# A change to a kernel

A Trainium2 kernel in raw Bass. Each change is traced through the code before it is run; then its result is given, and at the end why.

## The inputs

From the reference program:

~~~python
D_MODEL = 1024
BATCH = 1
SEQ = 1024
DEPTH = 1
GRID_W = 64
CTX_LEN = 256
HY_WIDTH = 512
HY_ORDER = 2
HY_COLS = (HY_ORDER + 1) * HY_WIDTH
S5_WIDTH = 512
S5_GROUP = 16
S5_GROUPS = S5_WIDTH // S5_GROUP
S5_STATE = 64
MIX_WIDTH = HY_WIDTH + S5_WIDTH
IN_COLS = HY_COLS + S5_WIDTH
SHORT_CONV = 3
POS_EMB_DIM = 33
FILTER_WIDTH = 64
FILTER_OUT = HY_ORDER * 2 * HY_WIDTH
DECAY_FAST = 0.3
DECAY_SLOW = 1.5
DECAY_TARGET = 1e-2
N_EXPERTS = 16
EXPERT_FF = 2816
CAPACITY_FACTOR = 2
N_MOD = 6
NORM_EPS = 1e-6
kernel_name = "hybrid_hyena_s5_ec_dit_block"
~~~

The reference program's inputs, by name, type and shape:

~~~text
x: float32 [1, 1024, 1024]
c: float32 [1, 1024]
ctx: float32 [1, 256, 1024]
c_ctx: float32 [1024]
mod_w: float32 [1, 1024, 6144]
mod_b: float32 [1, 6144]
norm1_g: float32 [1, 1024]
norm2_g: float32 [1, 1024]
w_in: float32 [1, 1024, 2048]
w_out: float32 [1, 1024, 1024]
conv_w: float32 [1, 3, 1536]
conv_b: float32 [1, 1536]
hy_w1: float32 [1, 33, 64]
hy_b1: float32 [1, 64]
hy_freq: float32 [1, 2, 64]
hy_w2: float32 [1, 64, 64]
hy_b2: float32 [1, 64]
hy_w3: float32 [1, 64, 2048]
hy_b3: float32 [1, 2048]
hy_bias: float32 [1, 2, 512]
s5_lam_re: float32 [1, 2, 32, 64]
s5_lam_im: float32 [1, 2, 32, 64]
s5_log_step: float32 [1, 2, 32]
s5_b_re: float32 [1, 2, 32, 64, 16]
s5_b_im: float32 [1, 2, 32, 64, 16]
s5_c_re: float32 [1, 2, 32, 16, 64]
s5_c_im: float32 [1, 2, 32, 16, 64]
s5_d: float32 [1, 512]
s5_glu_w: float32 [1, 512, 512]
s5_glu_b: float32 [1, 512]
router_w: float32 [1, 1024, 16]
ex_w_gate: float32 [1, 16, 1024, 2816]
ex_w_up: float32 [1, 16, 1024, 2816]
ex_w_down: float32 [1, 16, 2816, 1024]
final_g: float32 [1024]
~~~

## The kernel

This version passes the check below. Parts that the changes do not touch are left out, as marked.

~~~python
import math
from contextlib import ExitStack
import concourse.bass as bass
import numpy as np
from concourse import mybir
F32 = mybir.dt.float32
F32R = mybir.dt.float32r
I32 = mybir.dt.int32
U32 = mybir.dt.uint32
ALU = mybir.AluOpType
ACT = mybir.ActivationFunctionType
AX = mybir.AxisListType
P = 128
D = 1024
SEQ = 1024
CTX = 256
TOK = CTX + SEQ
KD = D // P
GRID = 64
HY = 512
HQ = HY // P
S5W = 512
NG, NP, NH = 32, 64, 16
PAIRS = NG // 2
T = 8
CH = TOK // T
CCH = CTX // T
XCH = SEQ // T
EPS = 1e-6
# ... lines 30 to 35 left out
NEXP = 2 * (T + 1)
LAGS = (2 * T - 1) * NH
ROWS = {"c": (0, 8), "c_ctx": (8, 8), "norm1": (16, 8), "conv": (24, 36), "conv_b": (60, 12),
        "d": (72, 4), "glu_b": (76, 4), "mod_b": (80, 16)}
NROWS = 96
def shape_constants():
# ... lines 42 to 55 left out
    inv = [fn(a).T / SEQ for a in (even, odd) for fn in (np.cos, np.sin)]
    out["dft_inverse"] = np.ascontiguousarray(np.stack([tiles(m) for m in inv])).astype(np.float32)
# ... lines 58 to 65 left out
    steps = np.concatenate([np.arange(T + 1), np.arange(T, -1, -1), np.arange(CH)])
# ... lines 67 to 69 left out
class Links:
    def __init__(self, eng, sem):
        self.eng, self.sem, self.n = eng, sem, 0
    def __call__(self, ins):
        self.n += 1
        ins.then_inc(self.sem, 1)
        self.eng.wait_ge(self.sem, self.n)
def bcast(ap, shape):
    return ap.unsqueeze(len(shape) - 1).to_broadcast(shape)
class Core:
    def __init__(self, nc, ctx, ins, consts, out):
        self.nc, self.ctx, self.i, self.c, self.out = nc, ctx, ins, consts, out
        self.base = -(-nc.sbuf_base // 32) * 32
        self.arena = ctx.enter_context(nc.sbuf_tensor("arena", [P, 206 * 256], F32))
        self.ps = ctx.enter_context(nc.psum_tensor("psum", [P, 8, 512], F32))
        a = self.arena
        kb = 256
        def at(first, n, start=0):
            return a[:, int((start + first) * kb):int((start + first) * kb) + int(n * kb)]
# ... lines 89 to 96 stand in the diff
        self.tmp = at(152, 24)
        self.bc = at(176, 20).rearrange("p (b n) -> p b n", b=5)
        small = at(196, 8)
        self.cols = small[:, 0:NROWS]
        self.mod_cols = small[:, 96:128].rearrange("p (j w) -> p j w", w=2)
        self.ident = small[:, 128:256]
        self.ones = small[:, 256:384]
        self.rstd = small[:, 384:400]
        self.inv_col = small[:, 400:404]
        self.scale1 = small[:, 404:420].rearrange("p (w k) -> p w k", w=2)
        self.gate_t = small[:, 420:436]
        self.idx_t = small[:, 436:452].bitcast(I32)
        self.idx_now = small[:, 452:453].bitcast(U32)
        self.inv_row = small[:, 512:1024]
        self.small = small
        self.extra = small[:, 1024:2048]
        s5p = at(204, 2)
        self.steps = s5p[:, 0:NEXP + CH]
# ... lines 115 to 120 left out
        self.mod_d = dram("scratch_mod", 4, D)
        self.z_u = nc.dram_tensor("scratch_u", (S5W, T, CH), F32).ap()
        self.z_y = nc.dram_tensor("scratch_y", (S5W, T, XCH), F32).ap()
        self.h2 = nc.dram_tensor("scratch_h2", (SEQ, D), F32).ap()
        self.moe = nc.dram_tensor("scratch_moe", (SEQ, D), F32).ap()
        self.stage_sems = []
    def over(self, name, first, n, dtype=F32R):
        return self.nc.alloc_sbuf_tensor_at(name, [P, n * 256], dtype, offset=self.base + first * 1024)[:, :]
    def sem(self, name):
        self.stage_sems.append(self.nc.alloc_semaphore(name=name))
        return self.stage_sems[-1]
# ... lines 132 to 136 left out
def prepare(k):
    nc, ps = k.nc, k.ps
    NC = 2 * PAIRS
    QA = 4
    NU, NSLOT = 24, 3
    tt, ts, stt = nc.vector.tensor_tensor, nc.vector.tensor_scalar, nc.vector.scalar_tensor_tensor
    sd = k.greg.rearrange("p (w j c) -> p w j c", w=2, j=8)
# ... lines 144 to 148 left out
    half = k.at(64, 4).rearrange("p (w c) -> p w c", w=2)
# ... lines 150 to 156 left out
    silu_c = k.at(136, 1).rearrange("p (k m) -> p k m", k=KD)
# ... lines 158 to 182 left out
    loaded, ready, turned, silu, colsd, hload, hmm, hready, sine, sload, rload, spread, sturned, bturned, brawd, ctd, bbd = (
        k.sem("a_" + n) for n in ("rows", "const", "turned", "silu", "cols", "hload", "hmm", "hready", "sine", "sload", "rload", "spread",
                                  "sturned", "bturned", "braw", "ct", "bbar"))
    used, ev, tr, rowput, kload, kmm, kf, absd, summed, asum, accd, amm, afree, sdr, own, pown, hybin = (
        k.sem("a_" + n) for n in ("used", "ev", "tr", "rowput", "kload", "kmm", "kf", "abs", "summed", "asum", "acc", "amm", "afree", "sd", "own", "pown", "hyb"))
    aready, adone, cn, otd, epd, bdd, str_, lmm, sev, put_in, put_out, put_lw = (
        k.sem("s_" + n) for n in ("aready", "adone", "cneg", "ot", "ep", "bd", "tr", "lmm", "ev", "put_in", "put_out", "put_lw"))
    dmm, cp, done = (k.sem("d_" + n) for n in ("mm", "cp", "done"))
    wgot = [k.sem(f"a_w{s}") for s in range(NSLOT)]
    biasin = [k.sem(f"a_bias{s}") for s in range(2)]
    dgot = [k.sem(f"d_got{s}") for s in range(2)]
    sput = [k.sem(f"d_put{s}") for s in range(2)]
    row_banks = (6, 0)
    def table(eng, link, out, q, d, cre, cim, first, sign, s0, s1):
        cols = slice(d * PAIRS + QA * q, d * PAIRS + QA * q + QA)
# ... lines 198 to 211 left out
    with nc.Block() as block:
        @block.sync
        def _(sp):
# ... lines 215 to 217 left out
            def unit(u):
# ... lines 219 to 221 left out
                sp.dma_start(wbuf[:, u % NSLOT], wmod[:, kk, c4 * 2 * D:(c4 + 1) * 2 * D]).then_inc(wgot[u % NSLOT], 16)
            def bias(c4):
                if c4 == 1:
                    sp.wait_ge(ready, 9)
                else:
                    sp.wait_ge(tr, 1)
# ... lines 228 to 230 left out
            def row_out(c4):
                sp.wait_ge(ev, c4 + 1)
# ... lines 233 to 242 left out
            def hyb(order):
                sp.wait_ge(absd, 8 * order + 7)
                sp.dma_start(fb[0:1, 0, 0, :], k.i["hy_bias"][0, order:order + 1, :]).then_inc(hybin, 16)
# ... lines 246 to 253 left out
            sp.dma_start(k.ident, k.c["identity"]).then_inc(loaded, 16)
# ... lines 255 to 556 left out
        def _(dve):
# ... lines 558 to 564 left out
            def kernel_rows(order, j):
# ... lines 566 to 576 left out
                tt(sd[:, 1, j, :], bw, fw, ALU.subtract).then_inc(kf, 1)
            def add_bias_tap(order):
                dve.wait_ge(amm, order + 1)
                dve.wait_ge(hybin, 16 * (order + 1))
                dve.wait_ge(kf, 8 * order + 8)
# ... lines 582 to 584 left out
                if order == 0:
                    nc.vector.reciprocal(k.inv_row, ps[:, 6, :]).then_inc(afree, 1)
                else:
                    nc.vector.reciprocal(k.inv_col, ps[:, 7, 0:HQ]).then_inc(afree, 1)
            def mod_row(c4):
# ... lines 590 to 592 left out
                tt(r, ps[:, 4, :], r, ALU.add).then_inc(ev, 1)
            def combine(g, pos):
# ... lines 595 to 600 left out
                if pair == 0:
                    tt(o[:, 2, :], b, h, ALU.subtract).then_inc(done, 1)
                else:
                    tt(o[:, 3, :], h, b, ALU.subtract).then_inc(done, 1)
# ... lines 605 to 610 left out
            def diagonals(q):
# ... lines 612 to 615 left out
                for w in range(2):
                    p = slice(NP * w, NP * w + NP)
                    for r in range(2):
                        src = bbar[p, r].rearrange("p (d a) h -> p d a h", d=2)[:, :, QA * q:QA * q + QA, :]
# ... lines 620 to 630 left out
            def steps1():
# ... lines 632 to 634 left out
                ts(w0, tau, float(T), None, ALU.mult).then_inc(aready, 1)
# ... lines 636 to 670 left out
            def modulation_columns():
                dve.wait_ge(tr, 1)
                r = ROWS["mod_b"][0]
                z = ps[:, 3, :].rearrange("p (b g r) -> p g b r", b=4, g=4)[:, :, :, 0:2]
                link(tt(k.mod_cols.rearrange("p (g b) w -> p g b w", g=4), z, bcast(k.cols[:, r:r + 16].rearrange("p (g b) -> p g b", g=4), [P, 4, 4, 2]), ALU.add))
                r = ROWS["norm1"][0]
                for w in range(2):
                    last = nc.vector.scalar_tensor_tensor(k.scale1[:, w, :], k.mod_cols[:, 8:16, w], 1.0, k.cols[:, r:r + 8], ALU.add, ALU.mult)
# ... lines 679 to 681 left out
            nc.vector.tensor_copy(k.cols, ps[:, 0, 0:NROWS]).then_inc(colsd, 1)
# ... lines 683 to 726 left out
            mod_row(2)
            states_table(2, 0)
            add_bias_tap(1)
            combine(4, 0)
            states_table(2, 1)
            combine(4, 1)
            diagonals(2)
            combine(5, 0)
            combine(5, 1)
            states_table(3, 0)
            combine(6, 0)
            states_table(3, 1)
            combine(6, 1)
            diagonals(3)
            combine(7, 0)
# ... lines 742 to 937 stand in the diff
    u = k.at(160, 16).rearrange("p (w c) -> p w c", w=8)
    mm, cp, own, done, inv, fin = k.sem(tag + "mm"), k.sem(tag + "cp"), k.sem(tag + "own"), k.sem(tag + "done"), k.sem(tag + "inv"), k.sem(tag + "fin")
    with nc.Block() as block:
        @block.sync
        def _(sp):
            for f in range(4):
                sp.dma_start(k.ring[:, f, :], k.c["dft_signal"][f].rearrange("p m k n -> p (m k n)")).then_inc(ring[f], 16)
                sp.dma_start(k.spec[:, :, f, :], k.spec_d[order, f].rearrange("p (a c) -> p a c", a=4)).then_inc(sgot[f], 16)
            for i in range(4):
                sp.wait_ge(mm, i + 1)
                sp.dma_start(k.ring[:, i, :], k.c["dft_inverse"][i].rearrange("p k n -> p (k n)")).then_inc(ring[i], 16)
        @block.tensor
        def _(pe):
            for f in range(4):
                pe.wait_ge(ring[f], 16)
# ... lines 953 to 958 left out
                last.then_inc(mm, 1)
            pe.wait_ge(done, 4)
            for n in range(8):
                par, tile = divmod(n, 4)
# ... lines 963 to 967 left out
                for cs in range(2):
                    m = k.ring[:, 2 * par + cs, :].rearrange("p (k n) -> p k n", k=4)
                    for kk in range(4):
                        a, b = m[:, kk, :], g[:, 2 * par + cs, kk, :]
                        a, b = (a[:, tile * P:(tile + 1) * P], b) if order == 0 else (b[:, tile * P:(tile + 1) * P], a)
                        last = nc.tensor.matmul(ps[:, n % 4, :], a, b, start=cs + kk == 0, stop=cs == 1 and kk == 3)
                last.then_inc(inv, 1)
        @block.scalar
        def _(act):
            for f in range(4):
                act.wait_ge(mm, f + 1)
                if f >= 2:
                    act.wait_ge(done, f - 1)
                nc.scalar.activation(half[:, f % 2, 0, :], ps[:, 4 * (f % 2) + 1, :], ACT.Copy)
                nc.scalar.activation(half[:, f % 2, 1, :], ps[:, 4 * (f % 2) + 3, :], ACT.Copy).then_inc(cp, 1)
        @block.vector
        def _(dve):
            link = Links(dve, own)
            tt = nc.vector.tensor_tensor
            for f in range(4):
# ... lines 988 to 990 left out
                co, so = half[:, f % 2, 0, :], half[:, f % 2, 1, :]
                re, um, reb, umb = (u[:, i, :] for i in range(4))
                tt(re, ps[:, b, :], co, ALU.add)
                tt(umb, ps[:, b, :], co, ALU.subtract)
                tt(um, ps[:, b + 2, :], so, ALU.add)
                link(tt(reb, ps[:, b + 2, :], so, ALU.subtract))
                for bar, (a, m) in enumerate(((re, um), (reb, umb))):
                    kre, kim = k.spec[:, 2 * bar, f, :], k.spec[:, 2 * bar + 1, f, :]
                    t0, t1, t2, t3 = (u[:, 4 + i, :] for i in range(4))
                    tt(t0, a, kre, ALU.mult)
# ... lines 1001 to 1003 left out
                    tt(a, t0, t1, ALU.add)
                    link(tt(m, t2, t3, ALU.subtract))
# ... lines 1006 to 1008 left out
                tt(g[:, 3, f, :], um, reb, ALU.subtract).then_inc(done, 1)
                dve.wait_ge(done, f + 1)
            for n in range(8):
                par, tile = divmod(n, 4)
                dve.wait_ge(inv, n + 1)
                if order == 0:
                    tt(k.v[:, n, :], ps[:, n % 4, :], k.x1[:, n, :], ALU.mult).then_inc(fin, 1)
# ... lines 1016 to 1018 left out
def s5(k):
    nc, ps = k.nc, k.ps
    NQ, A = 4, 4
# ... lines 1022 to 1029 left out
    smm, sev, angs, angc, sins, own, omm, oev, llgot, scand, std = (k.sem("q_" + n) for n in names)
    norm2 = k.at(164, 4)
    bgot = k.sem("q_rows")
    ugot, tgot, ogot, yput = ([k.sem(f"q_{n}{b}") for b in range(2)] for n in ("u", "in", "out", "put"))
    with nc.Block() as block:
        @block.sync
        def _(sp):
            src = k.z_u.rearrange("(g h) s j -> s h g j", h=NH)
            lsrc = k.s5_local.rearrange("a (w h) n -> w h a n", w=2)
            dst = k.z_y.rearrange("(g h) t j -> t h g j", h=NH)
            def load(q):
                b = q % 2
                sp.dma_start(et[b].rearrange("p r d a n -> p (r d a n)"), k.s5_in[q]).then_inc(tgot[b], 16)
                for s in range(T):
                    sp.dma_start(uc[b][NH * s:NH * s + NH, :, :], src[s, :, C * q:C * q + C, :]).then_inc(ugot[b], 16)
# ... lines 1045 to 1047 left out
            for w in range(2):
                for s in range(T):
                    sp.dma_start(ll[NH * s:NH * s + NH, :, w, :], lsrc[w, :, :, (T - 1 - s) * NH:(T - 1 - s) * NH + P]).then_inc(llgot, 16)
            for n, row in enumerate((k.G1, k.SH2, k.A2, k.G2)):
                sp.dma_start(k.bc[:, row, :], k.mod_d[n:n + 1, :].to_broadcast([P, D])).then_inc(bgot, 16)
            sp.dma_start(norm2, k.i["norm2_g"].to_broadcast([P, D])).then_inc(bgot, 16)
            sp.dma_start(k.bc[:, k.FG, :], k.i["final_g"].rearrange("(a n) -> a n", a=1).to_broadcast([P, D])).then_inc(bgot, 16)
# ... lines 1055 to 1061 left out
            for b in range(2):
                sp.wait_ge(yput[b], 16 * T * 2)
        @block.tensor
        def _(pe):
            def states(q):
                b = q % 2
                pe.wait_ge(tgot[b], 16 * (q // 2 + 1))
                pe.wait_ge(ugot[b], 16 * T * (q // 2 + 1))
# ... lines 1070 to 1085 left out
            def outputs(q):
                b = q % 2
                pe.wait_ge(ogot[b], 16 * (q // 2 + 1))
                if q == 0:
                    pe.wait_ge(llgot, 16 * 2 * T)
# ... lines 1091 to 1109 left out
        def _(act):
            def angles(q):
                cos, sin = arrays[q % 2][0:2]
                act.wait_ge(angs, q + 1)
                nc.scalar.activation(sin, sin, ACT.Sin, scale=TURN).then_inc(sins, 1)
# ... lines 1115 to 1137 left out
        def _(dve):
            link = Links(dve, own)
            tt, ts = nc.vector.tensor_tensor, nc.vector.tensor_scalar
            def angles(q):
# ... lines 1142 to 1145 left out
                for d in range(2):
                    cols = slice(d * PAIRS + A * q, d * PAIRS + A * q + A)
# ... lines 1148 to 1154 left out
            def factors(q):
                dec = arrays[q % 2][2]
                for d in range(2):
                    cols = slice(d * PAIRS + A * q, d * PAIRS + A * q + A)
# ... lines 1159 to 1186 left out
def glu_and_out(k):
    nc, ps = k.nc, k.ps
# ... lines 1189 to 1199 left out
    xhi, xlo, yhi, ylo, whi, wlo = (k.sem("g_" + n) for n in ("xhi", "xlo", "yhi", "ylo", "whi", "wlo"))
    loaded, pre, gel, mm, sig, fin, got, omm, own, xg, wgot, gwgot = (k.sem("g_" + n) for n in ("load", "pre", "gelu", "mm", "sig", "fin", "got", "omm", "own", "x", "w", "gw"))
    with nc.Block() as block:
        @block.sync
        def _(sp):
            sp.dma_start(yl, k.z_y.rearrange("(q p) t j -> p q (t j)", p=P)).then_inc(loaded, 16)
            for q in range(4):
                sp.dma_start(ul[:, q, :].rearrange("p (t j) -> p t j", t=T), k.z_u[q * P:(q + 1) * P, :, CCH:CH]).then_inc(loaded, 16)
            sp.dma_start(gw, k.i["s5_glu_w"].rearrange("l (q p) n -> p (l q) n", p=P)).then_inc(gwgot, 16)
            sp.dma_start(wo, k.i["w_out"].rearrange("l (q p) n -> p (l q) n", p=P)).then_inc(wgot, 16)
            sp.dma_start(x2, k.i["x"].rearrange("b (m p) n -> p (b m) n", p=P)).then_inc(xg, 16)
# ... lines 1211 to 1265 left out
        def _(pool):
            for kk in range(KD):
                pool.wait_ge(whi, kk + 1)
                nc.gpsimd.tensor_tensor(w_low[kk], wo[:, kk, :], w_high[kk].bitcast(F32), ALU.subtract).then_inc(wlo, 1)
# ... lines 1270 to 1300 left out
def route(k):
    nc, ps = k.nc, k.ps
# ... lines 1303 to 1305 left out
    sq = k.at(116, 4)
# ... lines 1307 to 1316 left out
    loaded, ss, mean, rt, hh, own, tr, tev, lmm, ex, atr, own3, ftr, exd = (k.sem("r_" + n) for n in ("load", "ss", "mean", "sqrt", "h2", "own", "tr", "tev", "lmm", "exp", "atr", "own3", "ftr", "exd"))
# ... lines 1318 to 1321 left out
        def _(sp):
            sp.dma_start(rw, k.i["router_w"].rearrange("l (k p) e -> p (l k) e", p=P)).then_inc(loaded, 16)
            for m in range(8):
                sp.wait_ge(hh, m + 1)
                sp.dma_start(k.h2[m * P:(m + 1) * P, :], h2[:, m % 3, :]).then_inc(put[m % 3], 16)
            sp.dma_start(k.moe.rearrange("(m p) n -> p m n", p=P), x2).then_inc(spilled, 16)
            for n in range(k.weights.NS):
                k.weights.load(sp, 0, n)
            for s in range(3):
                sp.wait_ge(put[s], 16 * len(range(s, 8, 3)))
            sp.wait_ge(spilled, 16)
        @block.scalar
        def _(act):
            for m in range(8):
                if m:
                    act.wait_ge(ss, m)
                nc.scalar.activation(sq, x2[:, m, :], ACT.Square, accum_out=k.rstd[:, m:m + 1]).then_inc(ss, 1)
            act.wait_ge(mean, 1)
            nc.scalar.activation(k.rstd[:, 0:8], k.rstd[:, 0:8], ACT.Sqrt).then_inc(rt, 1)
            for m in range(8):
                act.wait_ge(tr, m + 1)
                if m >= 2:
                    act.wait_ge(lmm, m - 1)
                nc.scalar.activation(h2t[:, m % 2, :], ps[:, 2 * (m % 2):2 * (m % 2) + 2, :].rearrange("p b n -> p (b n)"), ACT.Copy).then_inc(tev, 1)
            act.wait_ge(ex, 1)
            nc.scalar.activation(lg, lg, ACT.Exp).then_inc(exd, 1)
# ... lines 1348 to 1353 left out
        def _(pe):
            pe.wait_ge(loaded, 16)
            for m in range(8):
                pe.wait_ge(hh, m + 1)
                if m >= 2:
                    pe.wait_ge(tev, m - 1)
                for kk in range(KD):
                    last = nc.tensor.transpose(ps[:, 2 * (m % 2) + kk // 4, (kk % 4) * P:(kk % 4 + 1) * P], h2[:, m % 3, kk * P:(kk + 1) * P], k.ident)
                last.then_inc(tr, 1)
                if m:
                    logits(pe, m - 1)
            logits(pe, 7)
            pe.wait_ge(ex, 2)
            for m in range(4):
                last = nc.tensor.transpose(ps[0:NR, 5, m * P:(m + 1) * P], lg[:, 2 * m:2 * m + 2, :].rearrange("p h e -> p (h e)"), k.ident)
            last.then_inc(atr, 1)
            pe.wait_ge(ex, 3)
            for n, list_ in enumerate((vals, vrev, idf, irev)):
                last = nc.tensor.transpose(ps[:, 4, n * NR:(n + 1) * NR], list_, k.ident[0:NR, 0:NR])
            last.then_inc(ftr, 1)
# ... lines 1374 to 1420 left out
class Weights:
# ... lines 1422 to 1424 left out
    KH = KD // 2
    NS, NHI = 6, 3
# ... lines 1427 to 1429 left out
    def __init__(self, k):
        assert self.UNITS % self.NS == 0 and self.UNITS % self.NHI == 0
        self.raw = [k.over(f"w_raw{s}", 16 * s, 16, F32) for s in range(self.NS)]
        self.got = [k.ctx.enter_context(k.nc.semaphore(f"e_got{s}")) for s in range(self.NS)]
# ... lines 1434 to 1437 left out
    def load(self, eng, e, n):
        s, w = n % self.NS, self.elements(n)
        if n < self.DOWN:
            f0, cols = self.chunks[n // 4]
            k0 = self.KH * (n % 2)
            src = self.gate_up[n % 4 // 2][0, bass.ds(e, 1), :, k0:k0 + self.KH, f0:f0 + cols].rearrange("e p k f -> p (e k) f")
            dst = self.raw[s][:, 0:w].rearrange("p (k f) -> p k f", k=self.KH)
        else:
            d = n - self.DOWN
            src = self.down[d][0, bass.ds(e, 1)].rearrange("e p f n -> p (e f) n")
            dst = self.raw[s][:, 0:w].rearrange("p (f n) -> p f n", f=self.tiles[d])
        eng.dma_start(dst, src).then_inc(self.got[s], 16)
def experts(k):
    nc, ps = k.nc, k.ps
    wt = k.weights
    chunks, KH, NCW, FT, NS, NHI, UNITS, DOWN, tiles = wt.chunks, wt.KH, wt.NCW, wt.FT, wt.NS, wt.NHI, wt.UNITS, wt.DOWN, wt.tiles
    raw, got, elements = wt.raw, wt.got, wt.elements
# ... lines 1455 to 1477 left out
    def which(e):
        return bass.ds(e, 1)
    with nc.Block() as block:
        @block.sync
        def _(sp):
            def loads(e, first):
                for n in range(first, UNITS):
                    sp.wait_ge(used, multiplied(e, n - NS))
                    wt.load(sp, e, n)
            loads(0, NS)
            with sp.Fori(1, NE) as e:
                loads(e, 0)
        @block.gpsimd
        def _(pool):
            nc.gpsimd.memset(spare, 0.0).then_inc(spared, 1)
            nc.gpsimd.memset(zero, 0).then_inc(spared, 1)
            pool.wait_ge(spared, 2)
            nc.gpsimd.tensor_tensor(k.idx_now.bitcast(I32), k.idx_t[:, 0:1], zero, ALU.add).then_inc(idxr, 1)
            pool.wait_ge(idxr, 1)
            pool.indirect_dma_start(xe, None, k.h2, bass.IndirectOffsetOnAxis(ap=k.idx_now, axis=0)).then_inc(gat, 16)
            def tokens(e, last):
                if not last:
                    nc.gpsimd.tensor_tensor(idx_next.bitcast(I32), k.idx_t[:, bass.ds(e + 1, 1)], zero, ALU.add).then_inc(idxr, 1)
                    pool.wait_ge(idxr, 2 * e + 2)
                    pool.wait_ge(xtr, e + 1)
                    pool.wait_ge(spared, 2 * e + 2)
                    nc.gpsimd.tensor_tensor(spare, spare, spare, ALU.add).then_inc(spared, 1)
                    pool.indirect_dma_start(xe, None, k.h2, bass.IndirectOffsetOnAxis(ap=idx_next, axis=0)).then_inc(gat, 16)
                    pool.wait_ge(gat, e * 16 + 32)
                pool.wait_ge(yev, e + 2)
                if not last:
                    pool.wait_ge(spared, 2 * e + 3)
                    nc.gpsimd.tensor_tensor(spare, spare, spare, ALU.add).then_inc(spared, 1)
                pool.indirect_dma_start(k.moe, bass.IndirectOffsetOnAxis(ap=k.idx_now, axis=0), ye, None, compute_op=ALU.add).then_inc(put, 16)
                pool.wait_ge(put, e * 16 + 16)
                if not last:
                    nc.gpsimd.tensor_tensor(k.idx_now.bitcast(I32), idx_next.bitcast(I32), zero, ALU.add).then_inc(idxr, 1)
                    pool.wait_ge(idxr, 2 * e + 3)
            experts_of(pool, tokens)
        @block.tensor
        def _(pe):
# ... lines 1519 to 1523 left out
            def transpose_act(e, c):
# ... lines 1525 to 1527 left out
                for d in (2 * c, 2 * c + 1):
                    t = tiles[d]
                    cols = act_[:, 512 * (d % 2):512 * (d % 2) + P * t].rearrange("p (j i) -> p i j", i=t)
# ... lines 1531 to 1574 left out
        def _(act):
            def high_part(e, n):
                act.wait_ge(got[n % NS], e * (16 * UNITS // NS) + 16 * (n // NS + 1))
                act.wait_ge(used, multiplied(e, n - NHI))
                w = elements(n)
                nc.scalar.activation(high[n % NHI][:, 0:w], raw[n % NS][:, 0:w], ACT.Copy).then_inc(hi_done, 1)
# ... lines 1581 to 1606 left out
        def _(dve):
            def low_part(e, n):
                dve.wait_ge(hi_done, e * UNITS + n + 1)
                w = elements(n)
                nc.vector.tensor_tensor(low[n % NS][:, 0:w], raw[n % NS][:, 0:w], high[n % NHI][:, 0:w].bitcast(F32), ALU.subtract).then_inc(lo_done, 1)
# ... lines 1612 to 1640 left out
def finish(k):
# ... lines 1642 to 1644 left out
    sq = k.at(32, 4)
    ss, mean, rt, put, own = (k.sem("z_" + n) for n in ("ss", "mean", "sqrt", "put", "own"))
    outd, got = k.sem("z_out"), [k.sem(f"z_load{m}") for m in range(8)]
    with nc.Block() as block:
        @block.sync
        def _(sp):
            for m in range(8):
                sp.dma_start(x2[:, m, :], k.moe[m * P:(m + 1) * P, :]).then_inc(got[m], 16)
            for m in range(8):
                sp.wait_ge(put, m + 1)
                sp.dma_start(k.out[0, m * P:(m + 1) * P, :], o[:, m, :]).then_inc(outd, 16)
            sp.wait_ge(outd, 128)
        @block.scalar
        def _(act):
            for m in range(8):
                act.wait_ge(got[m], 16)
                if m:
                    act.wait_ge(rt, m)
                nc.scalar.activation(sq, x2[:, m, :], ACT.Square, accum_out=k.rstd[:, m:m + 1]).then_inc(ss, 1)
                act.wait_ge(mean, m + 1)
                nc.scalar.activation(k.rstd[:, m:m + 1], k.rstd[:, m:m + 1], ACT.Sqrt).then_inc(rt, 1)
        @block.vector
        def _(dve):
            link = Links(dve, own)
            for m in range(8):
                r = k.rstd[:, m:m + 1]
                dve.wait_ge(ss, m + 1)
                nc.vector.tensor_scalar(r, r, 1.0 / D, EPS, ALU.mult, ALU.add).then_inc(mean, 1)
                dve.wait_ge(rt, m + 1)
                link(nc.vector.reciprocal(r, r))
                dve.wait_ge(got[m], 16)
                nc.vector.scalar_tensor_tensor(o[:, m, :], x2[:, m, :], r, k.bc[:, k.FG, :], ALU.mult, ALU.mult).then_inc(put, 1)
# ... lines 1677 to 1680 left out
        k.weights = Weights(k)
# ... lines 1682 to 1707 left out
~~~

## The check

Each version is built for the chip and then run in the instruction-level simulator with its race detector on. The run must end, and the outputs must be finite and agree with the reference within bounds. A version can fail by a data race, a semaphore race, a deadlock, NaN or inf, wrong values, a read of memory that it has not written, or a refusal by the build. The simulator fills memory that was never written with NaN and refuses most reads of bytes that still belong to an earlier tile.

## Change 1, to the kernel above

~~~diff
--- before.py
+++ after.py
@@ -89,8 +89,8 @@
         self.at = at
         self.greg = at(0, 32)
         self.x2t = at(32, 16).rearrange("p (q t) -> p q t", q=HQ)
-        self.v = at(48, 16).rearrange("p (j c) -> p j c", j=8)
-        self.x1 = at(64, 16).rearrange("p (j c) -> p j c", j=8)
+        self.v = at(176, 16).rearrange("p (j c) -> p j c", j=8)
+        self.x1 = at(0, 16).rearrange("p (j c) -> p j c", j=8)
         self.h_high, self.h_low = (self.over(f"h_{n}", 48 + 40 * i, 40).rearrange("p (k t) -> p k t", k=KD) for i, n in enumerate(("high", "low")))
         self.spec = at(88, 32).rearrange("p (a f c) -> p a f c", a=4, f=4)
         self.ring = at(120, 32).rearrange("p (s n) -> p s n", s=4)
@@ -742,196 +742,271 @@
             combine(7, 1)
 def projection(k):
     nc, ps = k.nc, k.ps
-    NT = TOK // P
-    xin = k.at(0, 12).rearrange("p (s n) -> p s n", s=3)
-    xn = k.at(12, 8).rearrange("p (s n) -> p s n", s=2)
-    sq = k.at(20, 4)
-    got, ss, own_v, own_s, norm, tr, ev, tdone = k.sem("p_x"), k.sem("p_ss"), k.sem("p_dve"), k.sem("p_act"), k.sem("p_norm"), k.sem("p_tr"), k.sem("p_ev"), k.sem("p_sqrt")
-    h = k.over("p_h", 24, 8, F32).rearrange("p (s k t) -> p s k t", s=2, k=KD)
-    hhi, hlo, inv = k.sem("p_hhi"), k.sem("p_hlo"), k.sem("p_inv")
-    got3 = [k.sem(f"p_x{s}") for s in range(3)]
+    NT, NCT, NX = TOK // P, 16, 5
+    order = [(0, 0), (1, 0), (2, 0), (0, 1), (1, 1), (2, 1)] + [(c, s) for c in range(3, NCT) for s in range(3 if c >= 12 else 2)]
+    last_unit = {c: max(i for i, (x, _) in enumerate(order) if x == c) for c in range(NCT)}
+    spans = [(CTX, 512), (CTX + 512, 512), (0, CTX)]
+    tiles_of = [4, 8, NT]
+    late = {0: [4], 1: [5], 2: [6, 7], 4: [8], 6: [9]}
+    turns = {i: i - 11 for i in range(11, 27)}
+    xin = k.at(176, 4 * NX).rearrange("p (s n) -> p s n", s=NX)
+    xn = k.at(32, 8).rearrange("p (s n) -> p s n", s=2)
+    h = k.over("p_h", 40, 8, F32).rearrange("p (s k t) -> p s k t", s=2, k=KD)
+    sq = k.at(164, 4)
+    ubuf = k.at(164, 12)[:, 0:2 * TOK].rearrange("p (s n) -> p s n", s=2)
+    z_t = k.greg.rearrange("p (q t) -> p q t", q=2 * HQ)
+    got = [k.sem(f"p_x{s}") for s in range(NX)]
+    ss, mean, root, inv, norm, tr, ev, hhi, hlo = (k.sem("p_" + n) for n in ("ss", "mean", "root", "inv", "norm", "tr", "ev", "hhi", "hlo"))
+    mm, mid, conv, own, whi, wlo, vtr, vev = (k.sem("p_" + n) for n in ("mm", "mid", "conv", "own", "whi", "wlo", "vtr", "vev"))
+    uout = [k.sem(f"p_uout{s}") for s in range(2)]
     w_in = k.i["w_in"].rearrange("l (k p) n -> p (l k) n", p=P)
-    NW, NWH = 3, 3
+    NW = 3
     wraw = [k.over(f"p_wraw{s}", 128 + 8 * s, 8, F32).rearrange("p (k n) -> p k n", k=KD) for s in range(NW)]
     wlow = [k.over(f"p_wlow{s}", 128 + 8 * s, 8).rearrange("p (k n) -> p k n", k=KD) for s in range(NW)]
-    whigh = [k.over(f"p_whigh{s}", 152 + 4 * s, 4).rearrange("p (k n) -> p k n", k=KD) for s in range(NWH)]
-    whi, wlo = k.sem("p_whi"), k.sem("p_wlo")
+    whigh = [k.over(f"p_whigh{s}", 152 + 4 * s, 4).rearrange("p (k n) -> p k n", k=KD) for s in range(NW)]
     wgot = [k.sem(f"p_w{s}") for s in range(NW)]
-    def load_weights(sp, g):
-        sp.dma_start(wraw[g % NW], w_in[:, :, g * 256:(g + 1) * 256]).then_inc(wgot[g % NW], 16)
+    def half(slots, c):
+        return slots[(c // 2) % NW][:, :, (c % 2) * P:(c % 2 + 1) * P]
+    def out_of(c):
+        return z_t[:, c, :] if c < 8 else k.x2t[:, c - 8, :]
+    def rstd(ch):
+        return k.rstd[:, 2 * ch:2 * ch + 2]
     with nc.Block() as block:
         @block.sync
         def _(sp):
-            for n in range(NT):
-                if n >= 3:
-                    sp.wait_ge(norm, n - 2)
-                src = k.i["ctx"][0, n * P:(n + 1) * P, :] if n < 2 else k.i["x"][0, (n - 2) * P:(n - 1) * P, :]
-                sp.dma_start(xin[:, n % 3, :], src).then_inc(got3[n % 3], 16)
-            for g in range(NW):
-                load_weights(sp, g)
-        @block.scalar
-        def _(act):
-            def high_tile(n):
-                act.wait_ge(ev, n + 1)
-                nc.scalar.activation(k.h_high[:, :, n * P:(n + 1) * P], h[:, n % 2], ACT.Copy).then_inc(hhi, 1)
-            for n in range(NT):
-                act.wait_ge(got3[n % 3], 16 * (n // 3 + 1))
-                if n:
-                    act.wait_ge(ss, n)
-                nc.scalar.activation(sq, xin[:, n % 3, :], ACT.Square, accum_out=k.rstd[:, n:n + 1]).then_inc(ss, 1)
-                act.wait_ge(own_v, 1 + n)
-                nc.scalar.activation(k.rstd[:, n:n + 1], k.rstd[:, n:n + 1], ACT.Sqrt).then_inc(tdone, 1)
-                act.wait_ge(inv, n + 1)
-                if n >= 2:
-                    act.wait_ge(tr, n - 1)
-                nc.scalar.activation(xn[:, n % 2, :], xin[:, n % 3, :], ACT.Copy, scale=k.rstd[:, n:n + 1]).then_inc(norm, 1)
-                if n:
-                    high_tile(n - 1)
-            high_tile(NT - 1)
-        def evacuate(dve, n):
-            dve.wait_ge(tr, n + 1)
-            if n >= 2:
-                dve.wait_ge(hhi, n - 1)
-                dve.wait_ge(hlo, n - 1)
-            w = 1 if n < 2 else 0
-            for kk in range(KD):
-                last = nc.vector.tensor_scalar(h[:, n % 2, kk], ps[:, 2 * (n % 2) + kk // 4, (kk % 4) * P:(kk % 4 + 1) * P],
-                                               k.scale1[:, w, kk:kk + 1], k.mod_cols[:, kk, w:w + 1], ALU.mult, ALU.add)
-            last.then_inc(ev, 1)
-        @block.gpsimd
-        def _(pool):
-            for n in range(NT):
-                t = slice(n * P, (n + 1) * P)
-                pool.wait_ge(hhi, n + 1)
-                nc.gpsimd.tensor_tensor(k.h_low[:, :, t], h[:, n % 2], k.h_high[:, :, t].bitcast(F32), ALU.subtract).then_inc(hlo, 1)
-        @block.vector
-        def _(dve):
-            link = Links(dve, own_v)
-            for n in range(NT):
-                dve.wait_ge(ss, n + 1)
-                r = k.rstd[:, n:n + 1]
-                link(nc.vector.tensor_scalar(r, r, 1.0 / D, EPS, ALU.mult, ALU.add))
-                dve.wait_ge(tdone, n + 1)
-                nc.vector.reciprocal(r, r).then_inc(inv, 1)
-                if n:
-                    evacuate(dve, n - 1)
-            evacuate(dve, NT - 1)
-        @block.tensor
-        def _(pe):
-            for n in range(NT):
-                pe.wait_ge(norm, n + 1)
-                if n >= 2:
-                    pe.wait_ge(ev, n - 1)
-                for kk in range(KD):
-                    last = nc.tensor.transpose(ps[:, 2 * (n % 2) + kk // 4, (kk % 4) * P:(kk % 4 + 1) * P], xn[:, n % 2, kk * P:(kk + 1) * P], k.ident)
-                last.then_inc(tr, 1)
-    z_t = k.greg.rearrange("p (q t) -> p q t", q=2 * HQ)
-    ubuf = k.at(164, 12)[:, 0:2 * TOK].rearrange("p (s n) -> p s n", s=2)
-    mm, mid, conv, uout, own2 = k.sem("p_mm"), k.sem("p_mid"), k.sem("p_conv"), [k.sem(f"p_uout{s}") for s in range(2)], k.sem("p_own2")
-    NCT = 16
-    def half(slots, c):
-        return slots[(c // 2) % NW][:, :, (c % 2) * P:(c % 2 + 1) * P]
-    with nc.Block() as block:
-        @block.sync
-        def _(sp):
-            for g in range(NW, NCT // 2):
-                sp.wait_ge(mm, 2 * (g - NW) + 2)
-                load_weights(sp, g)
+            def tokens(n):
+                if n >= NX:
+                    sp.wait_ge(norm, n - NX + 1)
+                src = k.i["x"][0, n * P:(n + 1) * P, :] if n < 8 else k.i["ctx"][0, (n - 8) * P:(n - 7) * P, :]
+                sp.dma_start(xin[:, n % NX, :], src).then_inc(got[n % NX], 16)
+            def weights(g):
+                if g >= NW:
+                    sp.wait_ge(mm, last_unit[2 * (g - NW) + 1] + 1)
+                sp.dma_start(wraw[g % NW], w_in[:, :, g * 256:(g + 1) * 256]).then_inc(wgot[g % NW], 16)
+            for n in range(4):
+                tokens(n)
+            weights(0)
+            for n in range(4, 6):
+                tokens(n)
+            weights(1)
+            for n in range(6, NT):
+                tokens(n)
+            for g in range(2, NCT // 2):
+                weights(g)
             for q in range(HQ):
-                sp.wait_ge(conv, 12 + q + 1)
+                sp.wait_ge(conv, last_unit[12 + q] + 1)
                 sp.dma_start(k.z_u[q * P:(q + 1) * P].rearrange("p s k -> p (s k)"), ubuf[:, q % 2, :]).then_inc(uout[q % 2], 16)
             sp.wait_ge(uout[0], 32)
             sp.wait_ge(uout[1], 32)
         @block.tensor
         def _(pe):
-            for c in range(NCT):
+            def turn_tokens(n):
+                pe.wait_ge(norm, n + 1)
+                if n >= 2:
+                    pe.wait_ge(ev, n - 1)
+                for kk in range(KD):
+                    last = nc.tensor.transpose(ps[:, 4 + 2 * (n % 2) + kk // 4, (kk % 4) * P:(kk % 4 + 1) * P], xn[:, n % 2, kk * P:(kk + 1) * P], k.ident)
+                last.then_inc(tr, 1)
+            def turn_channels(m):
+                which, j = divmod(m, 8)
+                pe.wait_ge(conv, last_unit[4 * which + 3] + 1)
+                if m < 4:
+                    pe.wait_ge(ev, NT)
+                else:
+                    pe.wait_ge(vev, m - 3)
+                for q in range(HQ):
+                    src = z_t[:, which * HQ + q, :].rearrange("p (t r) -> p r t", r=2)[:, j // 4, (j % 4) * P:(j % 4 + 1) * P]
+                    last = nc.tensor.transpose(ps[:, 4 + m % 4, q * P:(q + 1) * P], src, k.ident)
+                last.then_inc(vtr, 1)
+            def product(i):
+                c, s = order[i]
                 pe.wait_ge(wlo, c + 1)
-                if c >= 2:
-                    pe.wait_ge(conv, c - 1)
-                b0 = 4 * (c % 2)
-                spans = [(CTX, 512), (CTX + 512, 512)] + ([(0, CTX)] if c >= 12 else [])
-                for b, (t0, n) in enumerate(spans):
-                    for kk in range(KD):
-                        o, t = ps[:, b0 + b, 0:n], slice(t0, t0 + n)
-                        nc.tensor.matmul(o, whigh[c % NWH][:, kk], k.h_high[:, kk, t], start=kk == 0, stop=False)
-                        nc.tensor.matmul(o, whigh[c % NWH][:, kk], k.h_low[:, kk, t], start=False, stop=False)
-                        last = nc.tensor.matmul(o, half(wlow, c)[:, kk], k.h_high[:, kk, t], start=False, stop=kk == KD - 1)
+                pe.wait_ge(hlo, tiles_of[s])
+                if i >= 4:
+                    pe.wait_ge(conv, i - 3)
+                t0, n = spans[s]
+                o, t = ps[:, i % 4, 0:n], slice(t0, t0 + n)
+                for kk in range(KD):
+                    nc.tensor.matmul(o, whigh[c % NW][:, kk], k.h_high[:, kk, t], start=kk == 0, stop=False)
+                    nc.tensor.matmul(o, whigh[c % NW][:, kk], k.h_low[:, kk, t], start=False, stop=False)
+                    last = nc.tensor.matmul(o, half(wlow, c)[:, kk], k.h_high[:, kk, t], start=False, stop=kk == KD - 1)
                 last.then_inc(mm, 1)
-        def out_of(c):
-            if c < 8:
-                return z_t[:, c, :]
-            return k.x2t[:, c - 8, :]
+            for n in range(4):
+                turn_tokens(n)
+            for i in range(len(order)):
+                product(i)
+                for n in late.get(i, []):
+                    turn_tokens(n)
+                if i in turns:
+                    turn_channels(turns[i])
         @block.scalar
         def _(act):
+            def squares(ch):
+                for n in (2 * ch, 2 * ch + 1):
+                    act.wait_ge(got[n % NX], 16 * (n // NX + 1))
+                    if n:
+                        act.wait_ge(ss, n)
+                    nc.scalar.activation(sq, xin[:, n % NX, :], ACT.Square, accum_out=k.rstd[:, n:n + 1]).then_inc(ss, 1)
+            def roots(ch):
+                act.wait_ge(mean, ch + 1)
+                nc.scalar.activation(rstd(ch), rstd(ch), ACT.Sqrt).then_inc(root, 1)
+            def scaled(n):
+                act.wait_ge(inv, n // 2 + 1)
+                if n >= 2:
+                    act.wait_ge(tr, n - 1)
+                nc.scalar.activation(xn[:, n % 2, :], xin[:, n % NX, :], ACT.Copy, scale=k.rstd[:, n:n + 1]).then_inc(norm, 1)
+            def high_tile(n):
+                act.wait_ge(ev, n + 1)
+                t0 = CTX + n * P if n < 8 else (n - 8) * P
+                nc.scalar.activation(k.h_high[:, :, t0:t0 + P], h[:, n % 2], ACT.Copy).then_inc(hhi, 1)
             def high_part(c):
                 act.wait_ge(wgot[(c // 2) % NW], 16 * (c // 2 // NW + 1))
-                if c >= NWH:
-                    act.wait_ge(mm, c - NWH + 1)
-                nc.scalar.activation(whigh[c % NWH], half(wraw, c), ACT.Copy).then_inc(whi, 1)
+                if c >= NW:
+                    act.wait_ge(mm, last_unit[c - NW] + 1)
+                nc.scalar.activation(whigh[c % NW], half(wraw, c), ACT.Copy).then_inc(whi, 1)
+            def middle(i):
+                c, s = order[i]
+                act.wait_ge(mm, i + 1)
+                if c == 8 and s == 0:
+                    act.wait_ge(tr, NT)
+                    act.wait_ge(hlo, NT)
+                r0, rb = ROWS["conv"][0], ROWS["conv_b"][0]
+                nc.scalar.activation(out_of(c)[:, 512 * s:512 * s + 512], ps[:, i % 4, :], ACT.Identity, bias=k.cols[:, rb + c:rb + c + 1], scale=k.cols[:, r0 + 12 + c:r0 + 13 + c]).then_inc(mid, 1)
+            squares(0)
+            squares(1)
+            roots(0)
+            scaled(0)
+            scaled(1)
+            roots(1)
+            scaled(2)
+            scaled(3)
+            squares(2)
             high_part(0)
+            for n in range(4):
+                high_tile(n)
+            roots(2)
+            scaled(4)
+            scaled(5)
+            squares(3)
             high_part(1)
-            for c in range(NCT):
-                if c + 2 < NCT:
-                    high_part(c + 2)
-                if c >= 12:
-                    continue
-                act.wait_ge(mm, c + 1)
-                r0, rb = ROWS["conv"][0], ROWS["conv_b"][0]
-                z = ps[:, 4 * (c % 2):4 * (c % 2) + 2, :].rearrange("p b n -> p (b n)")
-                nc.scalar.activation(out_of(c), z, ACT.Identity, bias=k.cols[:, rb + c:rb + c + 1], scale=k.cols[:, r0 + 12 + c:r0 + 13 + c]).then_inc(mid, 1)
+            high_tile(4)
+            roots(3)
+            scaled(6)
+            high_tile(5)
+            scaled(7)
+            squares(4)
+            high_part(2)
+            high_tile(6)
+            roots(4)
+            high_tile(7)
+            scaled(8)
+            middle(0)
+            middle(1)
+            middle(2)
+            high_tile(8)
+            scaled(9)
+            middle(3)
+            high_part(3)
+            for i in range(4, len(order)):
+                c, s = order[i]
+                if i == 7:
+                    high_tile(9)
+                if c < 12:
+                    middle(i)
+                if i == last_unit[c] and c + NW < NCT:
+                    high_part(c + NW)
+        @block.gpsimd
+        def _(pool):
+            for n in range(NT):
+                t0 = CTX + n * P if n < 8 else (n - 8) * P
+                t = slice(t0, t0 + P)
+                pool.wait_ge(hhi, n + 1)
+                nc.gpsimd.tensor_tensor(k.h_low[:, :, t], h[:, n % 2], k.h_high[:, :, t].bitcast(F32), ALU.subtract).then_inc(hlo, 1)
         @block.vector
         def _(dve):
-            link = Links(dve, own2)
+            link = Links(dve, own)
+            def means(ch):
+                dve.wait_ge(ss, 2 * ch + 2)
+                nc.vector.tensor_scalar(rstd(ch), rstd(ch), 1.0 / D, EPS, ALU.mult, ALU.add).then_inc(mean, 1)
+            def inverses(ch):
+                dve.wait_ge(root, ch + 1)
+                nc.vector.reciprocal(rstd(ch), rstd(ch)).then_inc(inv, 1)
+            def evacuate(n):
+                dve.wait_ge(tr, n + 1)
+                if n >= 2:
+                    dve.wait_ge(hhi, n - 1)
+                    dve.wait_ge(hlo, n - 1)
+                w = 0 if n < 8 else 1
+                for kk in range(KD):
+                    last = nc.vector.tensor_scalar(h[:, n % 2, kk], ps[:, 4 + 2 * (n % 2) + kk // 4, (kk % 4) * P:(kk % 4 + 1) * P],
+                                                   k.scale1[:, w, kk:kk + 1], k.mod_cols[:, kk, w:w + 1], ALU.mult, ALU.add)
+                last.then_inc(ev, 1)
             def low_part(c):
-                if c < NCT:
-                    dve.wait_ge(whi, c + 1)
-                    nc.vector.tensor_tensor(half(wlow, c), half(wraw, c), whigh[c % NWH].bitcast(F32), ALU.subtract).then_inc(wlo, 1)
-            low_part(0)
-            low_part(1)
-            for c in range(12):
-                low_part(c + 2)
-                dve.wait_ge(mid, c + 1)
-                z = ps[:, 4 * (c % 2):4 * (c % 2) + 2, :].rearrange("p b (r t) -> p (b r) t", t=GRID)
-                o = out_of(c).rearrange("p (r t) -> p r t", t=GRID)
+                dve.wait_ge(whi, c + 1)
+                nc.vector.tensor_tensor(half(wlow, c), half(wraw, c), whigh[c % NW].bitcast(F32), ALU.subtract).then_inc(wlo, 1)
+            def neighbours(i):
+                c, s = order[i]
+                dve.wait_ge(mid, i + 1)
+                z = ps[:, i % 4, :].rearrange("p (r t) -> p r t", t=GRID)
+                o = out_of(c)[:, 512 * s:512 * s + 512].rearrange("p (r t) -> p r t", t=GRID)
                 r0 = ROWS["conv"][0]
                 link(nc.vector.scalar_tensor_tensor(o[:, :, 1:GRID], z[:, :, 0:GRID - 1], k.cols[:, r0 + c:r0 + c + 1], o[:, :, 1:GRID], ALU.mult, ALU.add))
                 nc.vector.scalar_tensor_tensor(o[:, :, 0:GRID - 1], z[:, :, 1:GRID], k.cols[:, r0 + 24 + c:r0 + 25 + c], o[:, :, 0:GRID - 1], ALU.mult, ALU.add).then_inc(conv, 1)
-            for q in range(HQ):
-                c = 12 + q
-                low_part(c + 2)
-                dve.wait_ge(mm, c + 1)
+            def inputs(i):
+                c, s = order[i]
+                q = c - 12
+                dve.wait_ge(mm, i + 1)
                 if q >= 2:
                     dve.wait_ge(uout[q % 2], 16)
                 o = ubuf[:, q % 2, :].rearrange("p (s k) -> p s k", s=T)
-                b0 = 4 * (c % 2)
-                nc.vector.tensor_copy(o[:, :, 0:CCH], ps[:, b0 + 2, 0:CTX].rearrange("p (k s) -> p s k", s=T))
-                z = ps[:, b0:b0 + 2, :].rearrange("p b (k s) -> p s (b k)", s=T)
-                nc.vector.tensor_copy(o[:, :, CCH:CH], z).then_inc(conv, 1)
-    tr, ev = k.sem("v_tr"), k.sem("v_ev")
-    with nc.Block() as block:
-        @block.tensor
-        def _(pe):
-            for n in range(16):
-                which, j = n % 2, n // 2
-                if n >= 4:
-                    pe.wait_ge(ev, n - 3)
-                for q in range(HQ):
-                    src = z_t[:, which * HQ + q, :].rearrange("p (t r) -> p r t", r=2)[:, j // 4, (j % 4) * P:(j % 4 + 1) * P]
-                    last = nc.tensor.transpose(ps[:, n % 4, q * P:(q + 1) * P], src, k.ident)
-                last.then_inc(tr, 1)
-        @block.vector
-        def _(dve):
-            for n in range(16):
-                which, j = n % 2, n // 2
-                dve.wait_ge(tr, n + 1)
+                n = spans[s][1]
+                k0 = CCH + 64 * s if s < 2 else 0
+                nc.vector.tensor_copy(o[:, :, k0:k0 + n // T], ps[:, i % 4, 0:n].rearrange("p (k s) -> p s k", s=T)).then_inc(conv, 1)
+            def keep(m):
+                which, j = divmod(m, 8)
+                dve.wait_ge(vtr, m + 1)
                 if which:
-                    nc.vector.tensor_tensor(k.x1[:, j, :], ps[:, n % 4, :], k.inv_row, ALU.mult).then_inc(ev, 1)
+                    dve.wait_ge(vtr, 8)
+                    nc.vector.tensor_tensor(k.x1[:, j, :], ps[:, 4 + m % 4, :], k.inv_row, ALU.mult).then_inc(vev, 1)
                 else:
-                    nc.vector.tensor_copy(k.v[:, j, :], ps[:, n % 4, :]).then_inc(ev, 1)
+                    nc.vector.tensor_copy(k.v[:, j, :], ps[:, 4 + m % 4, :]).then_inc(vev, 1)
+            means(0)
+            inverses(0)
+            means(1)
+            inverses(1)
+            low_part(0)
+            for n in range(4):
+                evacuate(n)
+            means(2)
+            inverses(2)
+            evacuate(4)
+            means(3)
+            low_part(1)
+            inverses(3)
+            evacuate(5)
+            evacuate(6)
+            means(4)
+            low_part(2)
+            inverses(4)
+            evacuate(7)
+            for i in range(len(order)):
+                c, s = order[i]
+                if i == 4:
+                    evacuate(8)
+                if i == 6:
+                    evacuate(9)
+                if c < 12:
+                    neighbours(i)
+                else:
+                    inputs(i)
+                if i == last_unit[c] and c + NW < NCT:
+                    low_part(c + NW)
+                if i - 1 in turns:
+                    keep(turns[i - 1])
 def long_conv(k, order):
     nc, ps = k.nc, k.ps
     tag = f"l{order}_"
-    g = k.greg.rearrange("p (a f c) -> p a f c", a=4, f=4)
+    g = k.at(48, 32).rearrange("p (a f c) -> p a f c", a=4, f=4)
     ring = [k.sem(tag + f"ring{s}") for s in range(4)]
     sgot = [k.sem(tag + f"spec{f}") for f in range(4)]
     half = k.at(152, 8).rearrange("p (b w c) -> p b w c", b=2, w=2)
~~~

### Trace

1. The hunks, in order.
   - Core: `k.v` moves to KiB 176..192 (inside `k.bc`), and `k.x1` to 0..16 (first half of `greg`).
   - projection setup: 36 units `order`; `xin` 5 slots at 176..196; `xn` 32..40; `p_h` 40..48; `sq` and `ubuf` at 164; `whigh` has 3 slots; new semaphores.
   - projection body: three blocks become one. Products use banks 0-3 (`i % 4`); both kinds of transposes use banks 4-7.
   - long_conv: `g` moves to 48..80.

2. Unit table. `order` gives i0 (0,0), i1 (1,0), i2 (2,0), i3 (0,1), i4 (1,1), i5 (2,1), i6 (3,0), i7 (3,1), then two per channel up to i23 (11,1), then three per channel: c=12 is i24-26 and c=15 is i33-35. So `last_unit` is 3, 4, 5, 7 for c=0..3, 15 for c=7, 23 for c=11 and 35 for c=15.

3. Space and semaphores. `xin` ends at 176 + 4·5 = 196, exactly where `small` begins. `ubuf` holds 2·1280 floats = 10 KiB of its 12. Semaphores formed by projection: old 8+3+3+2+3+6+2 = 27, new 5+9+8+2+3 = 27. No growth here.

4. Token DMA slots. Does `tokens(5)` overwrite slot 0 too early? `sp.wait_ge(norm, n - NX + 1)` is norm≥1, so `scaled(0)` has finished reading. For n=9 it is norm≥5, so `scaled(4)` is done. The squares of those tiles precede through `ss`, `mean`, `inv`. Closed.

5. Start of the run, by engine. ACT does `squares(0)`, `squares(1)`, `roots(0)` (mean 1 from DVE), then `scaled(0)` and `scaled(1)` (inv 1). PE does `turn_tokens(0)` and `(1)`, giving tr=2. ACT does `roots(1)`, `scaled(2)` (tr≥1), `scaled(3)` (tr≥2), `squares(2)` and `high_part(0)`, giving whi=1. DVE does `means(0)`, `inverses(0)`, `means(1)`, `inverses(1)`, then `low_part(0)` on whi≥1, giving wlo=1. All of these are met.

6. Tiles 0..3. DVE `evacuate(0)` needs tr≥1. PE `turn_tokens(2)` needs norm≥3 and ev≥1; `(3)` needs ev≥2. `evacuate(2)` needs hhi≥1 and hlo≥1, which ACT `high_tile(0)` and the Pool loop give. After `evacuate(3)`, ev=4, and ACT's four `high_tile` calls bring hhi to 4, Pool hlo to 4. Closed.

7. Units 0 and 1. PE `product(0)` needs wlo≥1 and hlo≥4; both hold. Then `late[0] = [4]`: `turn_tokens(4)` needs norm≥5, from ACT `scaled(4)` after `roots(2)`, whose mean 3 comes from DVE `means(2)`. tr=5. DVE `evacuate(4)` passes, then `means(3)` (ss≥8 from `squares(3)`), then `low_part(1)` on whi≥2, giving wlo=2. PE `product(1)` needs wlo≥2 and passes; `late[1] = [5]` gives tr=6 once `scaled(5)` has made norm≥6. DVE `inverses(3)` needs root≥4; ACT `roots(3)` follows `high_tile(4)`, which ev=5 lets go. DVE `evacuate(5)` passes on tr≥6. ev=6.

8. Unit 2. Who supplies wlo=3 for `product(2)`? The unit is (2,0), so `pe.wait_ge(wlo, c + 1)` is wlo≥3. The increments of `wlo` are only in `low_part`, in DVE order. The DVE lines are:
   `evacuate(5)`, `evacuate(6)`, `means(4)`, `low_part(2)`.
   So `low_part(2)` comes after `evacuate(6)`, which opens with `dve.wait_ge(tr, n + 1)`, that is tr≥7. `tr` is raised only by `turn_tokens`, one per tile, so 7 needs `turn_tokens(6)`. `late` has `2: [6, 7]`, and the PE loop is `product(i)` and then `for n in late.get(i, [])`. `turn_tokens(6)` therefore stands behind `product(2)`.

9. The cycle, with values. PE stands at wlo≥3 with wlo=2. DVE stands at tr≥7 with tr=6. Each needs an instruction queued behind the other's wait. Can a third engine break it? ACT and Pool raise neither `wlo` nor `tr`; SP raises only DMA semaphores. Could the engines pass their waits out of order? The waits sit in each engine's own instruction stream. The Trainium skill says engines have their own streams and program counters and synchronize only through semaphores; PE's reorder window pulls weight loads ahead but leaves matmuls in program order, and a pulled load would not issue the transposes anyway. Nothing in timing matters: both waits are unconditional.

10. The rest of the state agrees. ACT issues `scaled(6)` (tr≥5), `high_tile(5)` (ev≥6), `scaled(7)` (tr≥6), then `squares(4)` and `high_part(2)`, so whi=3 is available; then `high_tile(6)` waits on ev≥7 for ever. The supply of whi is not the obstacle; the DVE order is.

11. Remaining places, briefly. Product banks: `conv, i - 3` for unit i covers unit i-4, the previous user of bank i%4; `neighbours` waits on `mid`, so ACT and DVE do not share the bank at once. Banks 4-7: `turn_channels` for m<4 waits for ev≥10, later ones on `vev, m - 3`; the two transpose kinds are separated.

12. Does `x2t` (32..48) clobber `xn` and `h`? `middle` at (8,0) waits `tr, NT` and `hlo, NT`, covering the last readers. Does `x1` (0..16) clobber z_t channels 0-3? `keep` with `which=1` waits vtr≥9, and the v transposes are m=0..7. Does `v` clobber `xin`? `turn_channels(0)` waits for ev≥10, which implies norm=10. All closed.

13. Is the overlay of `v` with `k.bc` safe? The printed loads of `k.bc` are in s5; the call order is in lines left out, so nothing is taken from it. `g` at 48..80 lies on dead `h_high` and clear of `x1`, `spec` and `ring`.

14. Weighing. The overlays and bank counts printed hold up, but PE and DVE block each other at unit 2 on every schedule, before any later part is reached. The forecast is a hang in projection, with PE at wlo≥3 and DVE at tr≥7.

Verdict before the run: it deadlocks (chance of passing: 2 in 100).

### Result

The version deadlocked.

~~~text
DeadlockException: Deadlock detected!
simulate(): machine quiescent with 12 timeline(s) still parked — deadlock:
  Core 0: PE waits for DVE, DVE waits for PE.
  The program has branches, so an instruction said to be still to come may never run.
  Core 0: PE is stuck at I-1752 (EventSemaphore, just before kernel.py:830): p_wlo (Sem125) is 2 and must be >= 3. DVE I-3107 (TensorTensor, kernel.py:946) would add 1, but comes 10 instructions after I-3095, where DVE is stuck; 13 more instructions would add to it.
  Core 0: DVE is stuck at I-3095 (EventSemaphore, just before kernel.py:941): p_tr (Sem116) is 6 and must be >= 7. PE I-1786 (Matmult, kernel.py:808) would add 1, but comes 33 instructions after I-1752, where PE is stuck; 3 more instructions would add to it.
  Core 0: SP is stuck at I-1620 (DMACopy, kernel.py:785): p_mm (Sem120) is 2 and must be >= 5. PE I-1776 (Matmult, kerne
~~~

## Trying a fix

Steps 8 and 9 found it: PE at `p_wlo` 2 of 3, DVE at `p_tr` 6 of 7. `low_part(2)` must precede `evacuate(6)`. The same slip follows: `neighbours(3)` needs ACT's `middle(3)`, queued behind `high_tile(8)`, which needs `evacuate(8)`, placed only at `i == 4`.

~~~diff
--- before.py
+++ after.py
@@ -985,12 +985,12 @@
             inverses(3)
             evacuate(5)
+            low_part(2)
             evacuate(6)
             means(4)
-            low_part(2)
             inverses(4)
             evacuate(7)
             for i in range(len(order)):
                 c, s = order[i]
-                if i == 4:
+                if i == 3:
                     evacuate(8)
                 if i == 6:
~~~

ACT reaches `high_part(2)` with ev 6 and tr 6, so wlo reaches 3 and PE turns tiles 6 and 7. `evacuate(8)` at unit 3 needs tr 9; `product(4)` needs only wlo 2, hlo 8 and conv 1, all earlier. Then ev 9 frees `middle(3)` and `high_part(3)`. No count or buffer changes. Tile 9 and the later units close on recount. The remaining risk is the overlay of `k.v` on `k.bc`, whose call order is left out. Chance of passing: 84 in 100.

The patched version passed the check.

The run confirms both moves together; neither was run alone, nor the patched version on a chip. The patch cures both cycles and keeps the single block, the five input slots and the overlays. DVE now waits for `tr` 9, hence for `product(4)`, before `neighbours(3)`; ACT's order, with `high_tile(8)` ahead of `middle(3)`, already asked for that. The second cycle could also be mended on ACT, with `middle(3)` and `high_part(3)` both ahead of `high_tile(8)`.

## Why change 1 failed

A wait can pass only if enough increments to reach its count come from instructions that do not stand, directly or through other engines, behind that same wait. This follows from the Trainium skill's architecture page: engines have separate instruction streams that meet only through semaphores.

Before the change the tile transposes had a block of their own, ended before the first product, so no weight wait stood ahead of them. A chip would hang too, since the waits are unconditional.

The trace in hindsight. The trace's forecast was right. Steps 8 and 9 decided it, and their values are those that the message prints. The unit table, the 27 old and 27 new semaphores, the slot waits and the bank waits hold on a recount.

The trace stopped short in one place. Steps 10 and 11 do not follow ACT past `high_tile(6)`, so the cycle of `high_tile(8)` and `neighbours(3)` goes unseen. `low_part(3)`, which waits for `whi` 4 from `high_part(3)`, would have closed the same loop. No run showed this second cycle, as the patch moved `evacuate(8)` before any run could reach it.

The patched version keeps the overlays of steps 12 and 13, so the check accepts them, `k.v` on `k.bc` included. Step 13 left that call order to lines that are left out.

To carry over. When several blocks are merged into one hand-interleaved schedule, list for each wait the instruction whose increment brings its semaphore to the count, and see what stands before that instruction on its own engine. After finding one cycle, go on to the end of each engine's list, since a second one can hide behind the first.
